# A change to a kernel

A Trainium2 kernel in Tile. Each change is traced through the code before it is run; then its result is given, and at the end why.

## The inputs

From the reference program:

~~~python
D_MODEL = 1024
BATCH = 1
SEQ = 1024
DEPTH = 1
CHUNK = 64
D_MIX = D_MODEL
D_MLSTM = D_MIX // 2
N_MLSTM_HEADS = 4
DH_MLSTM = D_MLSTM // N_MLSTM_HEADS
CONV_W = 4
D_GMLP = D_MIX - D_MLSTM
N_GMLP_GROUPS = 8
DG_GMLP = D_GMLP // N_GMLP_GROUPS
GMLP_BLOCK = 128
D_IN = 4 * D_MLSTM + 2 * N_MLSTM_HEADS + 2 * D_GMLP
N_EXPERT_GROUPS = 4
EXPERTS_PER_GROUP = 8
N_EXPERTS = N_EXPERT_GROUPS * EXPERTS_PER_GROUP
TOP_K = 2
D_FF_EXPERT = 512
MOE_BLOCK = 128
EPS = 1e-6
kernel_name = "hymba_mlstm_gmlp_hiermoe"
_drawn_inputs = setup_inputs
def setup_inputs(seed: int = 0) -> dict:
    key = jax.random.key(seed)
    ks = jax.random.split(key, 20)
    f32 = jnp.float32
    nrm = lambda k, shape, scale: jax.random.normal(k, shape, f32) * scale
    return {
        "x": nrm(ks[0], (BATCH, SEQ, D_MODEL), 1.0),
        "norm1_g": 1.0 + nrm(ks[1], (DEPTH, D_MODEL), 0.02),
        "w_in": nrm(ks[2], (DEPTH, D_MODEL, D_IN), D_MODEL ** -0.5),
        "conv_qk": nrm(ks[3], (DEPTH, CONV_W, 2 * D_MLSTM), CONV_W ** -0.5),
        "b_igate": nrm(ks[4], (DEPTH, N_MLSTM_HEADS), 0.1),
        "b_fgate": jnp.linspace(3.0, 6.0, N_MLSTM_HEADS, dtype=f32)[None, :] + nrm(ks[5], (DEPTH, N_MLSTM_HEADS), 0.1),
        "g_mlstm_out": 1.0 + nrm(ks[6], (DEPTH, D_MLSTM), 0.02),
        "g_gmlp_v": 1.0 + nrm(ks[7], (DEPTH, D_GMLP), 0.02),
        "w_spatial": nrm(ks[8], (DEPTH, N_GMLP_GROUPS, GMLP_BLOCK, GMLP_BLOCK), 0.5 * GMLP_BLOCK ** -0.5),
        "b_spatial": 1.0 + nrm(ks[9], (DEPTH, N_GMLP_GROUPS, GMLP_BLOCK), 0.01),
        "g_gmlp_out": 1.0 + nrm(ks[10], (DEPTH, D_GMLP), 0.02),
        "w_out": nrm(ks[11], (DEPTH, D_MIX, D_MODEL), D_MIX ** -0.5),
        "norm2_g": 1.0 + nrm(ks[12], (DEPTH, D_MODEL), 0.02),
        "w_router_group": nrm(ks[13], (DEPTH, D_MODEL, N_EXPERT_GROUPS), D_MODEL ** -0.5),
        "b_router_group": nrm(ks[14], (DEPTH, N_EXPERT_GROUPS), 0.01),
        "w_router_expert": nrm(ks[15], (DEPTH, D_MODEL, N_EXPERTS), D_MODEL ** -0.5),
        "b_router_expert": nrm(ks[16], (DEPTH, N_EXPERTS), 0.01),
        "w_gate": nrm(ks[17], (DEPTH, N_EXPERTS, D_MODEL, D_FF_EXPERT), D_MODEL ** -0.5),
        "w_up": nrm(ks[18], (DEPTH, N_EXPERTS, D_MODEL, D_FF_EXPERT), D_MODEL ** -0.5),
        "w_down": nrm(ks[19], (DEPTH, N_EXPERTS, D_FF_EXPERT, D_MODEL), D_FF_EXPERT ** -0.5),
        "final_g": 1.0 + nrm(jax.random.fold_in(key, 99), (D_MODEL,), 0.02),
    }
def setup_inputs(seed=0):
    import zlib
    import numpy as np
    out = dict(_drawn_inputs(seed))
    spreads = {}
    factors = {'b_igate': 64.0,
     'g_mlstm_out': 10.359,
     'g_gmlp_v': 51.568,
     'b_spatial': 64.0,
     'g_gmlp_out': 10.788,
     'b_router_group': 24.626,
     'b_router_expert': 21.091,
     'final_g': 8.064,
     'norm2_g': 5.913}
    for name, (base, spread) in spreads.items():
        noise = np.random.default_rng([zlib.crc32(name.encode()), seed]).standard_normal(out[name].shape)
        drawn = base * np.exp(spread * noise) if base else spread * noise
        out[name] = __import__('jax').numpy.asarray(drawn.astype(out[name].dtype))
    for name, factor in factors.items():
        out[name] = (out[name] * factor).astype(out[name].dtype)
    return out
~~~

## The kernel

This version passes the check below. Parts that the changes do not touch are left out, as marked.

~~~python
import math
from contextlib import ExitStack
import concourse.bass as bass
import concourse.tile as tile
from concourse import mybir
from concourse.bass import ds
from concourse._compat import with_exitstack
from concourse.masks import make_identity
F32 = mybir.dt.float32
F32R = mybir.dt.float32r
BF16 = mybir.dt.bfloat16
I32 = mybir.dt.int32
AF = mybir.ActivationFunctionType
OP = mybir.AluOpType
AX = mybir.AxisListType
P = 128
T = 1024
D = 1024
KT = D // P
HALF = 512
NHALF = T // HALF
TT = HALF // P
NH = 4
# ... lines 24 to 27 left out
GW = [412, 412, 412, 410, 410]
G0 = [0, 412, 824, 1236, 1646]
SEG = [("v", 0, 512), ("o", 512, 1024), ("g", 1024, 1032), ("u", 1032, 1544), ("w", 1544, 2056)]
EPS = 1e-6
# ... lines 32 to 38 stand in the diff
@with_exitstack
def trunk_kernel(ctx: ExitStack, tc: tile.TileContext, x, norm1_g, w_in, conv_qk, b_igate, b_fgate,
                 g_mlstm_out, g_gmlp_v, w_spatial, b_spatial, g_gmlp_out, w_out, norm2_g,
                 w_router_group, b_router_group, w_router_expert, b_router_expert,
                 w_gate, w_up, w_down, final_g, out, probe=None):
    nc = tc.nc
    x2 = x.rearrange("b s d -> (b s) d")
    out2 = out.rearrange("b s d -> (b s) d")
# ... lines 47 to 54 stand in the diff
    small = ctx.enter_context(tc.tile_pool(name="small", bufs=2))
    def acc():
        return psum.tile([P, 512], F32, name="acc", bufs=5)
    def sm():
        return psum.tile([P, 512], F32, name="sm", bufs=3)
    def chunk(src, n):
        raw = ring.tile([P, 1024], F32, name="raw")
        if len(src.shape) == 3:
            a, b = src.shape[1], src.shape[2]
            nc.sync.dma_start(raw[:, :n].rearrange("p (a b) -> p a b", a=a), src)
        else:
            nc.sync.dma_start(raw[:, :n], src)
        return raw
    def split(raw, n):
        r = spl.tile([P, 1024], F32R, name="wr")
        l = spl.tile([P, 1024], F32R, name="wl")
        nc.scalar.activation(r[:, :n], raw[:, :n], AF.Copy)
        nc.vector.tensor_tensor(l[:, :n], raw[:, :n], r[:, :n].bitcast(F32), op=OP.subtract)
        return r, l
    def mm3(ps, ar, al, br, bl, first, last):
        nc.tensor.matmul(ps, ar, br, start=first, stop=False)
        nc.tensor.matmul(ps, ar, bl, start=False, stop=False)
        nc.tensor.matmul(ps, al, br, start=False, stop=last)
    def rstd_of(ssq, n, w):
        ms = small.tile([P, w], F32, name=f"ms{w}")
        nc.vector.tensor_scalar(ms, ssq, 1.0 / n, EPS, op0=OP.mult, op1=OP.add)
        rs = small.tile([P, w], F32, name=f"rs{w}")
        nc.gpsimd.tensor_tensor(rs, ms, nhalf[:, :w], op=OP.pow)
        return rs
    ident = const.tile([P, P], F32, name="ident")
# ... lines 85 to 92 stand in the diff
    nc.scalar.dma_start(rows[8:40], conv_qk.rearrange("o i (c p) -> (o i c) p", p=P))
    nc.scalar.dma_start(rows[40:44], g_mlstm_out.rearrange("o (c p) -> (o c) p", p=P))
    nc.scalar.dma_start(rows[44:48], g_gmlp_out.rearrange("o (c p) -> (o c) p", p=P))
    nc.scalar.dma_start(rows[48:56], b_spatial.rearrange("o g t -> (o g) t"))
# ... lines 97 to 109 stand in the diff
    gyc = cols[:, 40:48]
    bsc = cols[:, 48:56]
    bi = const.tile([4, 1], F32, name="bi")
    bf = const.tile([4, 1], F32, name="bf")
    nc.scalar.dma_start(bi, b_igate.rearrange("o h -> h o"))
    nc.scalar.dma_start(bf, b_fgate.rearrange("o h -> h o"))
    brt = const.tile([36, 1], F32, name="brt")
    nc.scalar.dma_start(brt[0:4], b_router_group.rearrange("o h -> h o"))
# ... lines 118 to 126 stand in the diff
    nc.vector.tensor_copy(sel, ident[0:4, 0:4].unsqueeze(2).to_broadcast([4, 4, P]))
    rst = mx.tile([4, HALF], F32, name="rst")
    nc.vector.memset(rst, 1.0)
    nc.vector.memset(rst.rearrange("p (c t) -> p c t", t=P)[:, :, 0:1], 0.0)
    mneg = mx.tile([P, P], F32, name="mneg")
    nc.gpsimd.memset(mneg, 0.0)
    nc.gpsimd.affine_select(mneg, mneg, pattern=[[1, P]], compare_op=OP.is_ge, fill=NEG, base=0,
                            channel_multiplier=-1)
    tri = mx.tile([P, P], F32, name="tri")
    nc.gpsimd.memset(tri, 1.0)
    nc.gpsimd.affine_select(tri, tri, pattern=[[1, P]], compare_op=OP.is_ge, fill=0.0, base=0,
                            channel_multiplier=-1)
# ... lines 139 to 145 stand in the diff
                nc.tensor.transpose(ps[:, g * P:(g + 1) * P], wsr[:, g], ident)
            nc.vector.tensor_tensor(wsT[:, 4 * q:4 * q + 4], ps.rearrange("p (g t) -> p g t", g=4),
                                    tri.unsqueeze(1).to_broadcast([P, 4, P]), op=OP.mult)
    su = const.tile([P, P], BF16, name="su")
    nc.gpsimd.memset(su, 1.0)
    nc.gpsimd.affine_select(su, su, pattern=[[1, P]], compare_op=OP.is_gt, fill=0.0, base=0,
                            channel_multiplier=-1)
    ones = const.tile([P, P], BF16, name="ones")
    nc.vector.memset(ones, 1.0)
    rev = const.tile([P, 8], F32, name="rev")
# ... lines 156 to 161 stand in the diff
    nc.gpsimd.iota(pay[:, :, :, 1], pattern=[[P, T // P], [T, 2]], base=0, channel_multiplier=1)
    nc.gpsimd.memset(pay[:, :, :, 3], 0)
    payf = pay.bitcast(F32)
    slots = dram.tile([POSR * NE, 4], I32, name="slots")
    sent = const.tile([P, NE * 4], I32, name="sent")
    nc.gpsimd.memset(sent, SENT)
    slots3 = slots.rearrange("(b p e) w -> p b (e w)", p=P, e=NE)
    for b in range(POSR // P):
        nc.scalar.dma_start(slots3[:, b], sent)
    od = dram.tile([2 * T, D], F32, name="od")
    halo = mx.tile([P, KT, 3], F32, name="halo")
    nc.vector.memset(halo, 0.0)
    hd = dram.tile([T, D], F32, name="hd")
# ... lines 175 to 208 stand in the diff
            for nm, s0, s1 in SEG:
                b0, b1 = max(a0, s0), min(a1, s1)
                if b0 >= b1:
                    continue
                src = ps[:, b0 - a0:b1 - a0]
                o0, o1 = b0 - s0, b1 - s0
# ... lines 215 to 227 left out
                elif nm == "o":
                    nc.scalar.activation(sg[:, t, o0:o1], src, AF.Sigmoid)
                elif nm == "g":
                    nc.vector.tensor_copy(gt[:, t, o0:o1], src)
# ... lines 232 to 238 stand in the diff
                n = 2 * GW[g]
                raw = chunk(w_in2[:, 2 * c:2 * c + 2, TM0 + G0[g]:TM0 + G0[g] + GW[g]], n)
                r, l = split(raw, n)
# ... lines 242 to 249 left out
        qkT = {}
        def qk(c):
            raw = chunk(w_in2[:, :, QK0 + c * P:QK0 + (c + 1) * P], 1024)
            r, l = split(raw, 1024)
            ps = acc()
            for k in range(KT):
                mm3(ps, r[:, k * P:(k + 1) * P], l[:, k * P:(k + 1) * P], xr[:, k], xl[:, k],
                    k == 0, k == KT - 1)
            pre = mx.tile([P, 3 + HALF], F32, name="pre", bufs=2)
# ... lines 259 to 272 stand in the diff
                nc.tensor.transpose(pi[:4, t * P:(t + 1) * P], gt[:, t, 0:4], ident)
# ... lines 274 to 280 stand in the diff
            nc.vector.scalar_tensor_tensor(na, fr, -1.0, fr, op0=OP.mult, op1=OP.min)
            nc.scalar.activation(na, na, AF.Exp)
            nc.scalar.activation(na, na, AF.Ln, bias=1.0)
            nc.vector.scalar_tensor_tensor(lf, fr, 0.0, na, op0=OP.min, op1=OP.subtract)
            m0 = 0.0 if hf == 0 else mprev[hf - 1]
# ... lines 286 to 303 left out
        def head(h, nm, wi, ac):
# ... lines 305 to 319 left out
            for c in range(TT):
                nc.tensor.transpose(pk[:, c * P:(c + 1) * P], k[:, c * P:(c + 1) * P], ident)
            kw = mx.tile([P, TT, P], F32, name="kw")
            nc.vector.tensor_tensor(kw, c3(pk), dt[:, :, P - 1:P].to_broadcast([P, TT, P]), op=OP.mult)
            pq = sm()
# ... lines 325 to 331 stand in the diff
            for cp in range(TT // 2):
                pu, pn = sm(), sm()
# ... lines 334 to 356 left out
                for j in range(2):
                    c = 2 * cp + j
                    nc.vector.scalar_tensor_tensor(y[:, c, h * P:(h + 1) * P], pn[:, j * 129:j * 129 + P],
                                                   den[:, c:c + 1], sg[:, c, h * P:(h + 1) * P],
# ... lines 361 to 375 stand in the diff
                nc.vector.scalar_tensor_tensor(vg[:, t], vg[:, t], rs, gvb, op0=OP.mult, op1=OP.mult)
            for g in range(NG):
                ps = sm()
                nc.tensor.matmul(ps[:, :TT * DG], wsT[:, g], vg[:, :, g * DG:(g + 1) * DG], start=True, stop=True)
# ... lines 380 to 389 left out
        if hf == 0:
            load_spatial()
        for h in range(NH):
            if h:
                qk(h)
# ... lines 395 to 469 stand in the diff
            nc.vector.tensor_tensor(o, o, t2.to_broadcast([P, TT, w]), op=OP.is_equal)
            return o, top
        eg = soft(lg[:, :, 0:4], 4, "g")
        og, pgt = first(eg, 4, "g")
        pg = red(eg, OP.add, "pg")
# ... lines 475 to 499 stand in the diff
        nc.vector.tensor_tensor(masks[:, t0:t0 + TT], ohs[0], ohs[1], op=OP.add)
        pr_ = sm()
        for t in range(TT):
            o = pr_[:, t * NE:(t + 1) * NE]
# ... lines 504 to 532 stand in the diff
        thr = rt.tile([1, 1, ns], F32, name="thr")
        nc.gpsimd.iota(thr, pattern=[[0, 1], [P, ns]], base=P, channel_multiplier=0,
                       allow_small_or_imprecise_dtypes=True)
        cmp = rt.tile([1, NE, ns], F32, name="cmp")
# ... lines 537 to 542 stand in the diff
        nc.vector.tensor_tensor_scan(cum, on, ex, 0.0, op0=OP.mult, op1=OP.add)
        nc.vector.tensor_copy(nx, cum[:, NE - 1:NE])
        sx = rt.tile([1, MAXX, 1], F32, name="sx")
        nc.gpsimd.iota(sx, pattern=[[1, MAXX], [0, 1]], base=0, channel_multiplier=0,
                       allow_small_or_imprecise_dtypes=True)
# ... lines 548 to 668 stand in the diff
        nc.vector.tensor_tensor(a, a, b, op=OP.add)
        ssq = small.tile([P, 1], F32, name="ssq1")
        nc.scalar.activation(b, a, AF.Square, accum_out=ssq)
        rs = rstd_of(ssq, D, 1)
        nc.vector.scalar_tensor_tensor(c, a, rs, fgb, op0=OP.mult, op1=OP.mult)
# ... lines 674 to 678 left out
def kernel(**inputs):
# ... lines 680 to 686 left out
    for name in _INS:
        a = _np.ascontiguousarray(inputs[name])
        arrays[f"in_{name}_dram"] = a
        args.append(nc.dram_tensor(f"in_{name}_dram", a.shape, _mybir.dt.from_np(a.dtype), kind="ExternalInput").ap())
    for i, (shape, dtype) in enumerate(_OUTS):
        dt = _mybir.dt.from_np(_np.dtype(dtype))
        args.append(nc.dram_tensor(f"out_{i}_dram", shape, dt, kind="ExternalOutput").ap())
# ... lines 694 to 698 left out
~~~

## The check

Each version is built for the chip and then run in the instruction-level simulator with its race detector on. The run must end, and the outputs must be finite and agree with the reference within bounds. A version can fail by a data race, a semaphore race, a deadlock, NaN or inf, wrong values, a read of memory that it has not written, or a refusal by the build. The simulator fills memory that was never written with NaN and refuses most reads of bytes that still belong to an earlier tile. Tile gives a tile its slot at its first write; tiles of one tag take their slots in the order in which the code first writes them, while other ready work may be reordered; a deadlock over slots is found when the kernel is built.

## Change 1, to the kernel above

~~~diff
--- before.py
+++ after.py
@@ -32,7 +32,8 @@
 NE = 32
 FF = 512
 NEG = -1e30
-SPILL = 2
+NSTAT = 2
+NHOT = 2
 MAXX = 16
 POSR = T + P
 SENT = 1 << 20
@@ -47,8 +48,8 @@
     w_in2 = w_in.rearrange("o (k p) e -> p (o k) e", p=P)
     w_out2 = w_out.rearrange("o (k p) e -> p (o k) e", p=P)
     const = ctx.enter_context(tc.tile_pool(name="const", bufs=1))
-    ring = ctx.enter_context(tc.tile_pool(name="ring", bufs=6))
-    spl = ctx.enter_context(tc.tile_pool(name="spl", bufs=3))
+    ring = ctx.enter_context(tc.tile_pool(name="ring", bufs=4))
+    spl = ctx.enter_context(tc.tile_pool(name="spl", bufs=4))
     psum = ctx.enter_context(tc.tile_pool(name="psum", bufs=1, space=bass.MemoryType.PSUM))
     dram = ctx.enter_context(tc.tile_pool(name="dram", bufs=1, space=bass.MemoryType.DRAM))
     rt = ctx.enter_context(tc.tile_pool(name="rt", bufs=1))
@@ -85,8 +86,10 @@
     make_identity(nc, ident)
     nhalf = const.tile([P, 64], F32, name="nhalf")
     nc.gpsimd.memset(nhalf, -0.5)
-    mixer = ctx.enter_context(ExitStack())
-    mx = mixer.enter_context(tc.tile_pool(name="mx", bufs=1))
+    stA = ctx.enter_context(ExitStack())
+    ma = stA.enter_context(tc.tile_pool(name="ma", bufs=1, side="right"))
+    stB = stA.enter_context(ExitStack())
+    mx = stB.enter_context(tc.tile_pool(name="mx", bufs=1, side="right"))
     rows = mx.tile([64, P], F32, name="rows")
     nc.gpsimd.memset(rows, 0.0)
     nc.sync.dma_start(rows[0:8], norm1_g.rearrange("o (c p) -> (o c) p", p=P))
@@ -97,13 +100,12 @@
     xt = {}
     def load_x(hf):
         for t in range(TT):
-            a = mx.tile([P, D], F32, name="xt", bufs=4)
+            a = ma.tile([P, D], F32, name="xt", bufs=4)
             nc.sync.dma_start(a, x2[ds((hf * TT + t) * P, P)])
             xt[hf, t] = a
-    load_x(0)
     pc = sm()
     nc.tensor.transpose(pc[:, :64], rows, ident[:64, :64])
-    cols = mx.tile([P, 64], F32, name="cols")
+    cols = ma.tile([P, 64], F32, name="cols")
     nc.vector.tensor_copy(cols, pc[:, :64])
     g1c = cols[:, 0:8]
     convc = cols[:, 8:40].rearrange("p (i c) -> p i c", i=4)
@@ -118,9 +120,9 @@
     nc.scalar.dma_start(brt[4:36], b_router_expert.rearrange("o h -> h o"))
     gvb = mx.tile([P, 512], F32, name="gvb")
     nc.scalar.dma_start(gvb, g_gmlp_v.to_broadcast([P, 512]))
-    g2b = mx.tile([P, D], F32, name="g2b")
+    g2b = ma.tile([P, D], F32, name="g2b")
     nc.scalar.dma_start(g2b, norm2_g.to_broadcast([P, D]))
-    wr = mx.tile([P, KT, 36], F32, name="wr_")
+    wr = ma.tile([P, KT, 36], F32, name="wr_")
     nc.scalar.dma_start(wr[:, :, 0:4], w_router_group.rearrange("o (k p) e -> p (o k) e", p=P))
     nc.scalar.dma_start(wr[:, :, 4:36], w_router_expert.rearrange("o (k p) e -> p (o k) e", p=P))
     sel = mx.tile([4, 4, P], F32, name="sel")
@@ -139,7 +141,7 @@
     wsT = mx.tile([P, NG, P], F32, name="wsT")
     def load_spatial():
         for q in range(2):
-            wsr = mx.tile([P, 4, P], F32, name="wsr")
+            wsr = ma.tile([P, D], F32, name="junk")[:, :512].rearrange("p (g s) -> p g s", g=4)
             nc.scalar.dma_start(wsr, w_spatial.rearrange("o g t s -> t (o g) s")[:, 4 * q:4 * q + 4])
             ps = sm()
             for g in range(4):
@@ -156,6 +158,18 @@
     nc.gpsimd.iota(rev, pattern=[[-1, 8]], base=8, channel_multiplier=0, allow_small_or_imprecise_dtypes=True)
     ioe = const.tile([P, NE], F32, name="ioe")
     nc.gpsimd.iota(ioe, pattern=[[1, NE]], base=0, channel_multiplier=0, allow_small_or_imprecise_dtypes=True)
+    ioc = const.tile([P, 1], F32, name="ioc")
+    nc.gpsimd.iota(ioc, pattern=[[0, 1]], base=0, channel_multiplier=1, allow_small_or_imprecise_dtypes=True)
+    ecol = const.tile([NE, 1], BF16, name="ecol")
+    nc.vector.tensor_copy(ecol, ioc[:NE])
+    keyr = const.tile([NE, NE], F32, name="keyr")
+    nc.gpsimd.iota(keyr, pattern=[[-1, NE]], base=NE - 1, channel_multiplier=0, allow_small_or_imprecise_dtypes=True)
+    nc.vector.tensor_scalar(keyr[:, 0:NSTAT], keyr[:, 0:NSTAT], 1e6, None, op0=OP.add)
+    keyc = const.tile([NE, 1], F32, name="keyc")
+    nc.vector.tensor_scalar(keyc, ioc[:NE], -1.0, float(NE - 1), op0=OP.mult, op1=OP.add)
+    keyb = const.tile([NE, 1], F32, name="keyb")
+    nc.vector.tensor_scalar(keyb, ioc[:NE], float(NSTAT), 1e6, op0=OP.is_lt, op1=OP.mult)
+    nc.vector.tensor_tensor(keyc, keyc, keyb, op=OP.add)
     masks = const.tile([P, T // P, NE], BF16, name="masks")
     pay = const.tile([P, T // P, 2, 4], I32, name="pay")
     nc.gpsimd.iota(pay[:, :, :, 0], pattern=[[P, T // P], [0, 2]], base=0, channel_multiplier=1)
@@ -175,34 +189,38 @@
     xd = dram.tile([T, D], F32, name="xd")
     Cst = {}
     mprev = {}
-    def transposed(xs, scol):
-        r = mx.tile([P, KT, HALF], F32R, name="xTr")
-        l = mx.tile([P, KT, HALF], F32R, name="xTl")
-        for k in range(KT):
-            ps = sm()
-            for t in range(TT):
-                nc.tensor.transpose(ps[:, t * P:(t + 1) * P], xs[t][:, k * P:(k + 1) * P], ident)
-            nc.scalar.activation(r[:, k], ps, AF.Copy, scale=scol[:, k:k + 1])
-            nc.vector.scalar_tensor_tensor(l[:, k], ps, scol[:, k:k + 1], r[:, k].bitcast(F32),
-                                           op0=OP.mult, op1=OP.subtract)
-        return r, l
-    def half_mixer(hf):
-        xs = []
+    XR = ma.tile([P, KT, HALF], F32R, name="XR")
+    XL = ma.tile([P, KT, HALF], F32R, name="XL")
+    YR = ma.tile([P, 4, HALF], F32R, name="YR")
+    YL = ma.tile([P, 4, HALF], F32R, name="YL")
+    def transposed(xs, k, r, l, sc):
+        ps = sm()
+        for t in range(TT):
+            nc.tensor.transpose(ps[:, t * P:(t + 1) * P], xs[t][:, k * P:(k + 1) * P], ident)
+        nc.scalar.activation(r, ps, AF.Copy, scale=sc)
+        nc.vector.scalar_tensor_tensor(l, ps, sc, r.bitcast(F32), op0=OP.mult, op1=OP.subtract)
+    xns = {}
+    def prep_x(hf):
+        load_x(hf)
+        xns[hf] = []
         for t in range(TT):
             a = xt[hf, t]
-            junk = mx.tile([P, D], F32, name="junk")
+            junk = ma.tile([P, D], F32, name="junk")
             ssq = small.tile([P, 1], F32, name="ssq1")
             nc.scalar.activation(junk, a, AF.Square, accum_out=ssq)
             rs = rstd_of(ssq, D, 1)
             nc.vector.tensor_scalar(a, a, rs, None, op0=OP.mult)
-            xs.append(a)
-        xr, xl = transposed(xs, g1c)
+            xns[hf].append(a)
+    def xT(hf, ks):
+        for k in ks:
+            transposed(xns[hf], k, XR[:, k], XL[:, k], g1c[:, k:k + 1])
+    def half_mixer(hf):
+        xr, xl = XR, XL
         y = mx.tile([P, TT, D], F32, name="y")
         v1 = mx.tile([P, TT, NH, 129], F32, name="v1")
         nc.gpsimd.memset(v1[:, :, :, 128:129], 1.0)
         sg = y[:, :, 0:512]
         u = y[:, :, 512:1024]
-        vg = mx.tile([P, TT, 512], F32, name="vg")
         gt = mx.tile([P, TT, 8], F32, name="gt")
         def evac(ps, g, t):
             a0, a1 = G0[g], G0[g] + GW[g]
@@ -232,7 +250,10 @@
                 elif nm == "u":
                     nc.scalar.activation(u[:, t, o0:o1], src, AF.Gelu_apprx_tanh)
                 else:
-                    nc.scalar.activation(vg[:, t, o0:o1], src, AF.Gelu_apprx_tanh)
+                    if not vgt:
+                        vgt.append(mx.tile([P, TT, 512], F32, name="vg"))
+                    nc.scalar.activation(vgt[0][:, t, o0:o1], src, AF.Gelu_apprx_tanh)
+        vgt = []
         def group(g):
             ps = [acc() for _ in range(TT)]
             for c in range(4):
@@ -259,14 +280,13 @@
             nc.vector.tensor_copy(pre[:, 0:3], halo[:, c])
             nc.scalar.activation(pre[:, 3:], ps, AF.Copy)
             nc.vector.tensor_copy(halo[:, c], pre[:, HALF:HALF + 3])
-            cv = mx.tile([P, HALF], F32, name="cv")
+            cv = mx.tile([P, HALF], F32, name="qT" if c < NH else "kT", bufs=2)
             nc.vector.tensor_scalar(cv, pre[:, 0:HALF], convc[:, 0, c:c + 1], None, op0=OP.mult)
             for i in range(1, 4):
                 nc.vector.scalar_tensor_tensor(cv, pre[:, i:i + HALF], convc[:, i, c:c + 1], cv,
                                                op0=OP.mult, op1=OP.add)
-            q = mx.tile([P, HALF], F32, name="qT" if c < NH else "kT", bufs=2)
-            nc.scalar.activation(q, cv, AF.Silu)
-            qkT[c] = q
+            nc.scalar.activation(cv, cv, AF.Silu)
+            qkT[c] = cv
         def gates():
             pi, pf = sm(), sm()
             for t in range(TT):
@@ -274,7 +294,9 @@
                 nc.tensor.transpose(pf[:4, t * P:(t + 1) * P], gt[:, t, 4:8], ident)
             def row(n):
                 return mx.tile([4, HALF], F32, name=n)
-            ir, fr, na, m, b, wi = [row(n) for n in ("ir", "fr", "na", "m", "b", "wi")]
+            tmp = mx.tile([P, TT, 512], F32, name="vg")
+            ir, fr, na, m = [tmp[:4, n] for n in range(4)]
+            b, wi = row("b"), row("wi")
             lf, nm, a, en = fr, b, ir, na
             nc.vector.tensor_scalar(ir, pi[:4], bi, None, op0=OP.add)
             nc.vector.tensor_scalar(fr, pf[:4], bf, None, op0=OP.add)
@@ -325,7 +347,7 @@
             for c in range(TT):
                 nc.tensor.matmul(pq[:, c * P:(c + 1) * P], k[:, c * P:(c + 1) * P], q[:, c * P:(c + 1) * P],
                                  start=True, stop=True)
-            s = mx.tile([P, TT, P], F32, name="s", bufs=2)
+            s = dt
             nc.vector.scalar_tensor_tensor(s, c3(pq), P ** -0.5, dt, op0=OP.mult, op1=OP.mult)
             den = small.tile([P, TT], F32, name="den")
             nps = []
@@ -361,15 +383,16 @@
                                                    op0=OP.mult, op1=OP.mult)
         def norm_groups(t, c0, ng, w):
             yy = y[:, t, c0:c0 + ng * w].rearrange("p (g e) -> p g e", e=w)
-            sq = mx.tile([P, D], F32, name="junk")[:, :512].rearrange("p (g e) -> p g e", e=w)
+            sq = ma.tile([P, D], F32, name="junk")[:, :512].rearrange("p (g e) -> p g e", e=w)
             nc.scalar.activation(sq, yy, AF.Square)
             ssq = small.tile([P, ng], F32, name=f"ssq{ng}")
             nc.vector.tensor_reduce(ssq, sq, axis=AX.X, op=OP.add)
             rs = rstd_of(ssq, w, ng)
             nc.vector.tensor_tensor(yy, yy, rs.unsqueeze(2).to_broadcast([P, ng, w]), op=OP.mult)
         def gmlp():
+            vg = vgt[0]
             for t in range(TT):
-                junk = mx.tile([P, D], F32, name="junk")
+                junk = ma.tile([P, D], F32, name="junk")
                 ssq = small.tile([P, 1], F32, name="ssq1")
                 nc.scalar.activation(junk[:, :512], vg[:, t], AF.Square, accum_out=ssq)
                 rs = rstd_of(ssq, 512, 1)
@@ -395,75 +418,94 @@
                 qk(NH + h)
             head(h, *gg)
         group(3)
+        for t in range(TT):
+            norm_groups(t, 0, NH, P)
+        for k in range(4):
+            transposed([y[:, t] for t in range(TT)], k, YR[:, k], YL[:, k], gyc[:, k:k + 1])
         group(4)
-        for t in range(TT):
-            norm_groups(t, 0, NH, P)
         gmlp()
         for t in range(TT):
             norm_groups(t, 512, NG, DG)
-        yr, yl = transposed([y[:, t] for t in range(TT)], gyc)
-        hs = [mx.tile([P, D], F32, name="xt", bufs=4) for _ in range(TT)]
+        yk = [(YR[:, k], YL[:, k]) for k in range(4)] + [(XR[:, k], XL[:, k]) for k in range(4, 8)]
+        hs = [ma.tile([P, D], F32, name="xt", bufs=4) for _ in range(TT)]
         for t in range(TT):
             nc.sync.dma_start(hs[t], x2[ds((hf * TT + t) * P, P)])
-        for nh in range(2):
-            ps = [acc() for _ in range(TT)]
+        ps = [acc() for _ in range(TT)]
+        for c in range(4):
+            if c == 2:
+                for k in range(4, 8):
+                    transposed([y[:, t] for t in range(TT)], k, XR[:, k], XL[:, k], gyc[:, k:k + 1])
+            raw = chunk(w_out2[:, 2 * c:2 * c + 2, 0:512], 1024)
+            r, l = split(raw, 1024)
+            for t in range(TT):
+                for j in range(2):
+                    k = 2 * c + j
+                    mm3(ps[t], yk[k][0][:, t * P:(t + 1) * P], yk[k][1][:, t * P:(t + 1) * P],
+                        r[:, j * 512:(j + 1) * 512], l[:, j * 512:(j + 1) * 512], k == 0, k == KT - 1)
+        for t in range(TT):
+            nc.vector.tensor_tensor(hs[t][:, 0:512], ps[t], hs[t][:, 0:512], op=OP.add)
+        if hf + 1 == NHALF:
+            stB.close()
+            prefetch()
+        wo = [split(chunk(w_out2[:, 2 * c:2 * c + 2, 512:1024], 1024), 1024) for c in range(4)]
+        for t in range(TT):
+            po = acc()
             for c in range(4):
-                raw = chunk(w_out2[:, 2 * c:2 * c + 2, nh * 512:(nh + 1) * 512], 1024)
-                r, l = split(raw, 1024)
-                for t in range(TT):
-                    for j in range(2):
-                        k = 2 * c + j
-                        mm3(ps[t], yr[:, k, t * P:(t + 1) * P], yl[:, k, t * P:(t + 1) * P],
-                            r[:, j * 512:(j + 1) * 512], l[:, j * 512:(j + 1) * 512], k == 0, k == KT - 1)
-            for t in range(TT):
-                nc.vector.tensor_tensor(hs[t][:, nh * 512:(nh + 1) * 512], ps[t],
-                                        hs[t][:, nh * 512:(nh + 1) * 512], op=OP.add)
-        for t in range(TT):
-            nc.sync.dma_start(hd[ds((hf * TT + t) * P, P)], hs[t])
+                for j in range(2):
+                    k = 2 * c + j
+                    mm3(po, yk[k][0][:, t * P:(t + 1) * P], yk[k][1][:, t * P:(t + 1) * P],
+                        wo[c][0][:, j * 512:(j + 1) * 512], wo[c][1][:, j * 512:(j + 1) * 512], k == 0, k == KT - 1)
+            nc.vector.tensor_tensor(hs[t][:, 512:1024], po, hs[t][:, 512:1024], op=OP.add)
+            nc.gpsimd.dma_start(hd[ds((hf * TT + t) * P, P)], hs[t])
+            logits(hf * TT + t, hs[t])
+            if hf + 1 == NHALF:
+                route(hf * TT + t, 1)
         if hf + 1 < NHALF:
-            load_x(hf + 1)
-        route(hf, hs)
-        if probe:
-            for t in range(TT):
-                nc.sync.dma_start(probe["h2"][ds((hf * TT + t) * P, P)], hs[t])
-                nc.sync.dma_start(probe["y"][ds((hf * TT + t) * P, P)], y[:, t])
-    def route(hf, hs):
-        lg = mx.tile([P, TT, 36], F32, name="lg")
-        for t in range(TT):
-            junk = mx.tile([P, D], F32, name="junk")
-            ssq = small.tile([P, 1], F32, name="ssq1")
-            nc.scalar.activation(junk, hs[t], AF.Square, accum_out=ssq)
-            rs = rstd_of(ssq, D, 1)
-            nc.vector.scalar_tensor_tensor(hs[t], hs[t], rs, g2b, op0=OP.mult, op1=OP.mult)
-            nc.sync.dma_start(xd[ds((hf * TT + t) * P, P)], hs[t])
-            pl = sm()
-            xk = mx.tile([P, D], F32, name="junk")
-            for q in range(2):
-                ps = sm()
-                for j in range(4):
-                    k = 4 * q + j
-                    nc.tensor.transpose(ps[:, j * P:(j + 1) * P], hs[t][:, k * P:(k + 1) * P], ident)
-                nc.scalar.activation(xk[:, q * 512:(q + 1) * 512], ps, AF.Copy)
-            for k in range(KT):
-                nc.tensor.matmul(pl[:36, 0:P], wr[:, k], xk[:, k * P:(k + 1) * P], start=k == 0, stop=k == KT - 1)
-            lt = mx.tile([36, P], F32, name="lt")
-            nc.vector.tensor_scalar(lt, pl[:36, 0:P], brt, None, op0=OP.add)
-            pt = sm()
-            nc.tensor.transpose(pt[:, :36], lt, ident[:36, :36])
-            nc.vector.tensor_copy(lg[:, t], pt[:, :36])
+            prep_x(hf + 1)
+            xT(hf + 1, range(4))
+            route(hf * TT, TT)
+            xT(hf + 1, range(4, 8))
+    lga = ma.tile([P, T // P, 36], F32, name="lga")
+    def logits(g, h):
+        junk = ma.tile([P, D], F32, name="junk")
+        ssq = small.tile([P, 1], F32, name="ssq1")
+        nc.scalar.activation(junk, h, AF.Square, accum_out=ssq)
+        rs = rstd_of(ssq, D, 1)
+        nc.vector.scalar_tensor_tensor(h, h, rs, g2b, op0=OP.mult, op1=OP.mult)
+        nc.gpsimd.dma_start(xd[ds(g * P, P)], h)
+        pl = sm()
+        xk = ma.tile([P, D], F32, name="junk")
+        for q in range(2):
+            ps = sm()
+            for j in range(4):
+                k = 4 * q + j
+                nc.tensor.transpose(ps[:, j * P:(j + 1) * P], h[:, k * P:(k + 1) * P], ident)
+            nc.scalar.activation(xk[:, q * 512:(q + 1) * 512], ps, AF.Copy)
+        for k in range(KT):
+            nc.tensor.matmul(pl[:36, 0:P], wr[:, k], xk[:, k * P:(k + 1) * P], start=k == 0, stop=k == KT - 1)
+        lt = ma.tile([36, P], F32, name="lt")
+        nc.vector.tensor_scalar(lt, pl[:36, 0:P], brt, None, op0=OP.add)
+        pt = sm()
+        nc.tensor.transpose(pt[:, :36], lt, ident[:36, :36])
+        nc.vector.tensor_copy(lga[:, g], pt[:, :36])
+    scat = []
+    def route(t0, TT):
+        lg = lga[:, t0:t0 + TT]
+        def rtile(shape, dt, name):
+            return rt.tile([P, NHALF * 2] + list(shape[2:]), dt, name=name)[:, :TT]
         def red(a, op, n):
-            o = rt.tile([P, TT, 1], F32, name="r_" + n)
+            o = rtile([P, TT, 1], F32, name="r_" + n)
             nc.vector.tensor_reduce(o, a, axis=AX.X, op=op)
             return o
         def soft(a, w, n):
             mxv = red(a, OP.max, n + "m")
-            e = rt.tile([P, TT, w], F32, name="e_" + n)
+            e = rtile([P, TT, w], F32, name="e_" + n)
             nc.vector.tensor_tensor(e, a, mxv.to_broadcast([P, TT, w]), op=OP.subtract)
             nc.scalar.activation(e, e, AF.Exp)
             return e
         def first(e, w, n):
             top = red(e, OP.max, n + "t")
-            o = rt.tile([P, TT, w], F32, name="o_" + n)
+            o = rtile([P, TT, w], F32, name="o_" + n)
             nc.vector.tensor_tensor(o, e, top.to_broadcast([P, TT, w]), op=OP.is_equal)
             nc.vector.tensor_tensor(o, o, rev[:, 8 - w:].unsqueeze(1).to_broadcast([P, TT, w]), op=OP.mult)
             t2 = red(o, OP.max, n + "f")
@@ -475,25 +517,24 @@
         nc.vector.reciprocal(pg, pg)
         nc.vector.tensor_tensor(pg, pg, pgt, op=OP.mult)
         le4 = lg[:, :, 4:36].rearrange("p t (g e) -> p t g e", g=4)
-        pr = rt.tile([P, TT, 4, 8], F32, name="pr")
+        pr = rtile([P, TT, 4, 8], F32, name="pr")
         nc.vector.tensor_tensor(pr, le4, og.unsqueeze(3).to_broadcast([P, TT, 4, 8]), op=OP.mult)
-        le = rt.tile([P, TT, 8], F32, name="le")
+        le = rtile([P, TT, 8], F32, name="le")
         nc.vector.tensor_reduce(le, pr.rearrange("p t g e -> p t e g"), axis=AX.X, op=OP.add)
         e8 = soft(le, 8, "e")
         o1, p1 = first(e8, 8, "a")
-        e8b = rt.tile([P, TT, 8], F32, name="e8b")
+        e8b = rtile([P, TT, 8], F32, name="e8b")
         nc.vector.scalar_tensor_tensor(e8b, o1, -2.0, e8, op0=OP.mult, op1=OP.add)
         o2, p2 = first(e8b, 8, "b")
-        ws = rt.tile([P, TT, 1], F32, name="ws")
+        ws = rtile([P, TT, 1], F32, name="ws")
         nc.vector.tensor_tensor(ws, p1, p2, op=OP.add)
         nc.vector.reciprocal(ws, ws)
         nc.vector.tensor_tensor(ws, ws, pg, op=OP.mult)
-        t0 = hf * TT
         nc.vector.tensor_tensor(payf[:, t0:t0 + TT, 0, 2:3], p1, ws, op=OP.mult)
         nc.vector.tensor_tensor(payf[:, t0:t0 + TT, 1, 2:3], p2, ws, op=OP.mult)
         ohs = []
         for o in (o1, o2):
-            oh = rt.tile([P, TT, 4, 8], F32, name="oh%d" % len(ohs))
+            oh = rtile([P, TT, 4, 8], F32, name="oh%d" % len(ohs))
             nc.vector.tensor_tensor(oh, og.unsqueeze(3).to_broadcast([P, TT, 4, 8]),
                                     o.unsqueeze(2).to_broadcast([P, TT, 4, 8]), op=OP.mult)
             ohs.append(oh.rearrange("p t g e -> p t (g e)"))
@@ -504,29 +545,52 @@
             for b in range(t0 + t):
                 nc.tensor.matmul(o, ones, masks[:, b], start=b == 0, stop=False)
             nc.tensor.matmul(o, su, masks[:, t0 + t], start=t0 + t == 0, stop=True)
-        val = rt.tile([P, TT, NE], F32, name="val")
+        val = rtile([P, TT, NE], F32, name="val")
         nc.vector.scalar_tensor_tensor(val, pr_[:, :TT * NE].rearrange("p (t e) -> p t e", e=NE), float(NE),
                                        ioe.unsqueeze(1).to_broadcast([P, TT, NE]), op0=OP.mult, op1=OP.add)
-        idx = const.tile([P, TT, 2], I32, name=f"idx{hf}")
+        idx = const.tile([P, TT, 2], I32, name=f"idx{t0}")
         for c in range(2):
-            pv = rt.tile([P, TT, NE], F32, name="pv")
+            pv = rtile([P, TT, NE], F32, name="pv")
             nc.vector.tensor_tensor(pv, val, ohs[c], op=OP.mult)
             nc.vector.tensor_copy(idx[:, :, c:c + 1], red(pv, OP.add, "ix"))
         for t in range(TT):
             for c in range(2):
-                nc.gpsimd.indirect_dma_start(
+                st = nc.gpsimd.indirect_dma_start(
                     out=slots, out_offset=bass.IndirectOffsetOnAxis(ap=idx[:, t, c:c + 1], axis=0),
                     in_=pay[:, t0 + t, c], in_offset=None)
+                for o in scat:
+                    tc.declare_no_dep(st.ins, o.ins, reason="every pair has a slot of its own")
+                scat.append(st)
     zcol = const.tile([4, 1], F32, name="zcol")
     nc.vector.memset(zcol, 0.0)
-    for hf in range(NHALF):
-        half_mixer(hf)
     nx = rt.tile([1, 1], I32, name="nx")
     tab = rt.tile([1, 2, MAXX], I32, name="tab")
+    perm = rt.tile([1, NE], I32, name="perm")
     def block_list():
         pc_ = sm()
         for b in range(T // P):
-            nc.tensor.matmul(pc_[:1, :NE], ones[:, 0:1], masks[:, b], start=b == 0, stop=b == T // P - 1)
+            nc.tensor.matmul(pc_[:NE, :NE], ones[:, :NE], masks[:, b], start=b == 0, stop=b == T // P - 1)
+        for b in range(T // P):
+            nc.tensor.matmul(pc_[:NE, NE:NE + 1], masks[:, b], ones[:, :1], start=b == 0, stop=b == T // P - 1)
+        key = rt.tile([NE, NE], F32, name="key")
+        nc.vector.scalar_tensor_tensor(key, pc_[:NE, :NE], float(NE), keyr, op0=OP.mult, op1=OP.add)
+        kc = rt.tile([NE, 1], F32, name="kc")
+        nc.vector.scalar_tensor_tensor(kc, pc_[:NE, NE:NE + 1], float(NE), keyc, op0=OP.mult, op1=OP.add)
+        rk = rt.tile([NE, 1], F32, name="rk")
+        gt_ = rt.tile([NE, NE], F32, name="gt_")
+        nc.vector.tensor_tensor(gt_, key, kc.to_broadcast([NE, NE]), op=OP.is_gt)
+        nc.vector.tensor_reduce(rk, gt_, axis=AX.X, op=OP.add)
+        oh = rt.tile([NE, NE], BF16, name="ohp")
+        nc.vector.tensor_scalar(oh, ioe[:NE], rk, None, op0=OP.is_equal)
+        nc.tensor.matmul(pc_[:1, 64:64 + NE], ecol, oh, start=True, stop=True)
+        nc.vector.tensor_copy(perm, pc_[:1, 64:64 + NE])
+        pr2 = sm()
+        rrow = rt.tile([1, NE], F32, name="rrow")
+        nc.tensor.transpose(pr2[:1, :NE], rk, ident[:NE, :NE])
+        nc.vector.tensor_copy(rrow, pr2[:1, :NE])
+        hot = rt.tile([1, NE], F32, name="hot")
+        nc.vector.tensor_scalar(hot, rrow, float(NSTAT), None, op0=OP.is_ge)
+        nc.vector.scalar_tensor_tensor(hot, rrow, float(NSTAT + NHOT), hot, op0=OP.is_lt, op1=OP.mult)
         cnt = rt.tile([1, NE, 1], F32, name="cnt")
         nc.vector.tensor_copy(cnt[:, :, 0], pc_[:1, :NE])
         ns = T // P - 1
@@ -537,6 +601,8 @@
         nc.vector.tensor_tensor(cmp, cnt.to_broadcast([1, NE, ns]), thr.to_broadcast([1, NE, ns]), op=OP.is_gt)
         ex = rt.tile([1, NE], F32, name="ex")
         nc.vector.tensor_reduce(ex, cmp, axis=AX.X, op=OP.add)
+        nc.vector.tensor_tensor(ex, ex, hot, op=OP.subtract)
+        nc.vector.tensor_scalar(ex, ex, 0.0, None, op0=OP.max)
         cum = rt.tile([1, NE], F32, name="cum")
         on = rt.tile([1, NE], F32, name="on")
         nc.vector.memset(on, 1.0)
@@ -548,121 +614,160 @@
         past = rt.tile([1, MAXX, NE], F32, name="past")
         nc.vector.tensor_tensor(past, cum.unsqueeze(1).to_broadcast([1, MAXX, NE]),
                                 sx.to_broadcast([1, MAXX, NE]), op=OP.is_le)
-        es = rt.tile([1, MAXX], F32, name="es")
+        es = rt.tile([1, MAXX, 1], F32, name="es")
         nc.vector.tensor_reduce(es, past, axis=AX.X, op=OP.add)
-        bad = rt.tile([1, MAXX], F32, name="bad")
-        nc.vector.tensor_scalar(bad, es, float(NE), float(T), op0=OP.is_ge, op1=OP.mult)
-        nc.vector.tensor_scalar(tab[:, 0], es, float(NE - 1), None, op0=OP.min)
+        nc.vector.tensor_scalar(es, es, float(NE - 1), None, op0=OP.min)
+        nc.vector.tensor_copy(tab[:, 0], es[:, :, 0])
         nc.vector.tensor_tensor(past, past, ex.unsqueeze(1).to_broadcast([1, MAXX, NE]), op=OP.mult)
         bs = rt.tile([1, MAXX], F32, name="bs")
         nc.vector.tensor_reduce(bs, past, axis=AX.X, op=OP.add)
         nc.vector.tensor_tensor(bs, sx[:, :, 0], bs, op=OP.subtract)
+        nc.vector.tensor_tensor(past, es.to_broadcast([1, MAXX, NE]),
+                                ioe[:1].unsqueeze(1).to_broadcast([1, MAXX, NE]), op=OP.is_equal)
+        nc.vector.tensor_tensor(past, past, hot.unsqueeze(1).to_broadcast([1, MAXX, NE]), op=OP.mult)
+        hs_ = rt.tile([1, MAXX], F32, name="hs_")
+        nc.vector.tensor_reduce(hs_, past, axis=AX.X, op=OP.add)
+        nc.vector.tensor_tensor(bs, bs, hs_, op=OP.add)
         nc.vector.tensor_scalar(bs, bs, float(P), float(P), op0=OP.mult, op1=OP.add)
-        nc.vector.tensor_tensor(bs, bs, bad, op=OP.max)
+        nc.vector.tensor_scalar(bs, bs, float(T), None, op0=OP.min)
         nc.vector.tensor_copy(tab[:, 1], bs)
+    wg4 = w_gate.rearrange("o e (k p) f -> (o e) p k f", p=P)
+    wu4 = w_up.rearrange("o e (k p) f -> (o e) p k f", p=P)
+    wd4 = w_down.rearrange("o e (k p) f -> (o e) p k f", p=P)
+    R1, R2, R3 = 4, 18, 5
+    rings = {1: ring}
+    cnt_ = [0]
+    def slot():
+        c = cnt_[0] % (R1 + R2 + R3)
+        cnt_[0] += 1
+        return rings[1 if c < R1 else 2 if c < R1 + R2 else 3].tile([P, 1024], F32, name="raw")
+    def wchunk(src):
+        raw = slot()
+        nc.sync.dma_start(raw.rearrange("p (a b) -> p a b", a=src.shape[1]), src)
+        return raw
+    def sources(e):
+        src = [w4[e] if isinstance(e, int) else w4[ds(e, 1)].rearrange("o p k f -> p (o k) f")
+               for w4 in (wg4, wu4, wd4)]
+        return [z[:, 2 * c:2 * c + 2] for z in src[:2] for c in range(4)] + [src[2][:, k:k + 1] for k in range(4)]
+    early = [z for e in range(NSTAT) for z in sources(e)]
+    ready = []
+    def prefetch():
+        rings[2] = ctx.enter_context(tc.tile_pool(name="ring2", bufs=R2, reuse_waits="tile"))
+        while len(ready) < R1 + R2 and early:
+            ready.append(wchunk(early.pop(0)))
+    prep_x(0)
+    xT(0, range(8))
+    for hf in range(NHALF):
+        half_mixer(hf)
     block_list()
-    mixer.close()
-    mo = ctx.enter_context(tc.tile_pool(name="mo", bufs=2))
+    stA.close()
+    mo = ctx.enter_context(tc.tile_pool(name="mo", bufs=2, side="right", reuse_waits="tile"))
     xes = [mo.tile([P, D], F32, name=f"xe{i}", bufs=1) for i in range(3)]
     for a in xes:
         nc.gpsimd.memset(a, 0.0)
-    sl = mo.tile([P, NE, 4], I32, name="sl", bufs=1)
-    nc.sync.dma_start(sl, slots3[:, 0].rearrange("p (e w) -> p e w", w=4))
-    slf = sl.bitcast(F32)
-    wg4 = w_gate.rearrange("o e (k p) f -> (o e) p k f", p=P)
-    wu4 = w_up.rearrange("o e (k p) f -> (o e) p k f", p=P)
-    wd4 = w_down.rearrange("o e (k p) f -> (o e) p k f", p=P)
-    ring2 = ctx.enter_context(tc.tile_pool(name="ring2", bufs=14))
-    cnt_ = [0]
-    def wchunk(src):
-        cnt_[0] += 1
-        pool = ring if cnt_[0] % 20 < 6 else ring2
-        raw = pool.tile([P, 1024], F32, name="raw")
-        a = src.shape[1]
-        nc.sync.dma_start(raw.rearrange("p (a b) -> p a b", a=a), src)
-        return raw
-    def wsrc(w4, e):
-        if isinstance(e, int):
-            return w4[e]
-        return w4[ds(e, 1)].rearrange("o p k f -> p (o k) f")
-    def gather(i, ti):
-        a = xes[i % 3]
+    rings[3] = ctx.enter_context(tc.tile_pool(name="ring3", bufs=R3, reuse_waits="tile"))
+    slots5 = slots.rearrange("(b e) w -> b e w", e=NE)
+    ngat = [0]
+    def fetch(e, base):
+        sx_ = mo.tile([P, 1, 4], I32, name="sx_", bufs=6)
+        if isinstance(base, int):
+            nc.sync.dma_start(sx_, slots5[base:base + P, ds(e, 1)])
+        else:
+            nc.sync.dma_start(sx_, slots5[ds(base, P), ds(e, 1)])
+        a = xes[ngat[0] % 3]
+        ngat[0] += 1
         nc.gpsimd.indirect_dma_start(out=a, out_offset=None, in_=xd,
-                                     in_offset=bass.IndirectOffsetOnAxis(ap=ti, axis=0),
+                                     in_offset=bass.IndirectOffsetOnAxis(ap=sx_[:, 0, 0:1], axis=0),
                                      bounds_check=T - 1, oob_is_err=False)
-        return a
+        return a, sx_[:, 0, 1:2], sx_.bitcast(F32)[:, 0, 2:3]
     def split_ps(ps, r, l):
         nc.scalar.activation(r, ps, AF.Copy)
         nc.vector.tensor_tensor(l, ps, r.bitcast(F32), op=OP.subtract)
-    def expert(e, xe, pi, wc):
-        xr = mo.tile([P, KT, P], F32R, name="xer")
-        xl = mo.tile([P, KT, P], F32R, name="xel")
-        for q in range(2):
+    def expert(raws, blks):
+        xs = []
+        for xe, _, _ in blks:
+            xr = mo.tile([P, KT, P], F32R, name="xer")
+            xl = mo.tile([P, KT, P], F32R, name="xel")
+            for q in range(2):
+                ps = sm()
+                for j in range(4):
+                    k = 4 * q + j
+                    nc.tensor.transpose(ps[:, j * P:(j + 1) * P], xe[:, k * P:(k + 1) * P], ident)
+                split_ps(ps.rearrange("p (k t) -> p k t", t=P), xr[:, 4 * q:4 * q + 4], xl[:, 4 * q:4 * q + 4])
+            xs.append((xr, xl))
+        gu = []
+        for m in range(2):
+            ps = [acc() for _ in blks]
+            for c in range(4):
+                r, l = split(raws[4 * m + c], 1024)
+                for b in range(len(blks)):
+                    for j in range(2):
+                        k = 2 * c + j
+                        mm3(ps[b], xs[b][0][:, k], xs[b][1][:, k], r[:, j * 512:(j + 1) * 512],
+                            l[:, j * 512:(j + 1) * 512], k == 0, k == KT - 1)
+            gu.append(ps)
+        hs = []
+        for b in range(len(blks)):
+            hid = mo.tile([P, FF], F32, name="hid")
+            nc.scalar.activation(hid, gu[0][b], AF.Silu)
+            nc.vector.tensor_tensor(hid, hid, gu[1][b], op=OP.mult)
+            hr = mo.tile([P, 4, P], F32R, name="hr")
+            hl = mo.tile([P, 4, P], F32R, name="hl")
             ps = sm()
             for j in range(4):
-                k = 4 * q + j
-                nc.tensor.transpose(ps[:, j * P:(j + 1) * P], xe[:, k * P:(k + 1) * P], ident)
-            split_ps(ps.rearrange("p (k t) -> p k t", t=P), xr[:, 4 * q:4 * q + 4], xl[:, 4 * q:4 * q + 4])
-        gu = []
-        for w4 in (wg4, wu4):
-            src = wsrc(w4, e)
-            ps = acc()
-            for c in range(4):
-                r, l = split(wchunk(src[:, 2 * c:2 * c + 2]), 1024)
-                for j in range(2):
-                    k = 2 * c + j
-                    mm3(ps, xr[:, k], xl[:, k], r[:, j * 512:(j + 1) * 512], l[:, j * 512:(j + 1) * 512],
-                        k == 0, k == KT - 1)
-            gu.append(ps)
-        hid = mo.tile([P, FF], F32, name="hid")
-        nc.scalar.activation(hid, gu[0], AF.Silu)
-        nc.vector.tensor_tensor(hid, hid, gu[1], op=OP.mult)
-        hr = mo.tile([P, 4, P], F32R, name="hr")
-        hl = mo.tile([P, 4, P], F32R, name="hl")
-        ps = sm()
-        for j in range(4):
-            nc.tensor.transpose(ps[:, j * P:(j + 1) * P], hid[:, j * P:(j + 1) * P], ident)
-        split_ps(ps.rearrange("p (k t) -> p k t", t=P), hr, hl)
-        yo = mo.tile([P, D], F32, name="yo")
-        src = wsrc(wd4, e)
-        pd = [acc(), acc()]
+                nc.tensor.transpose(ps[:, j * P:(j + 1) * P], hid[:, j * P:(j + 1) * P], ident)
+            split_ps(ps.rearrange("p (k t) -> p k t", t=P), hr, hl)
+            hs.append((hr, hl))
+        pd = [[acc(), acc()] for _ in blks]
         for k in range(4):
-            r, l = split(wchunk(src[:, k:k + 1]), 1024)
+            r, l = split(raws[8 + k], 1024)
+            for b in range(len(blks)):
+                for nh in range(2):
+                    mm3(pd[b][nh], hs[b][0][:, k], hs[b][1][:, k], r[:, nh * 512:(nh + 1) * 512],
+                        l[:, nh * 512:(nh + 1) * 512], k == 0, k == 3)
+        for b, (_, pi, wc) in enumerate(blks):
+            yo = mo.tile([P, D], F32, name="yo")
             for nh in range(2):
-                mm3(pd[nh], hr[:, k], hl[:, k], r[:, nh * 512:(nh + 1) * 512], l[:, nh * 512:(nh + 1) * 512],
-                    k == 0, k == 3)
-        nc.scalar.activation(yo[:, :512], pd[0], AF.Copy, scale=wc)
-        nc.vector.tensor_scalar(yo[:, 512:], pd[1], wc, None, op0=OP.mult)
-        nc.gpsimd.indirect_dma_start(out=od, out_offset=bass.IndirectOffsetOnAxis(ap=pi, axis=0),
-                                     in_=yo, in_offset=None, bounds_check=2 * T - 1, oob_is_err=False)
-    slots5 = slots.rearrange("(b e) w -> b e w", e=NE)
-    def extra(i, ei, bi_):
-        sx_ = mo.tile([P, 1, 4], I32, name="sx_")
-        nc.sync.dma_start(sx_, slots5[ds(bi_, P), ds(ei, 1)])
-        xe = gather(i, sx_[:, 0, 0:1])
-        expert(ei, xe, sx_[:, 0, 1:2], sx_.bitcast(F32)[:, 0, 2:3])
-    def regs(i):
-        ei = nc.values_load(tab[0:1, 0, i], engines=(mybir.EngineType.SP,), min_val=0, max_val=NE - 1,
-                            skip_runtime_bounds_check_because="clamped where it is made")
-        bi_ = nc.values_load(tab[0:1, 1, i], engines=(mybir.EngineType.SP,), min_val=0, max_val=T,
-                             skip_runtime_bounds_check_because="clamped where it is made")
-        return ei, bi_
-    xn = [gather(0, sl[:, 0, 0:1]), gather(1, sl[:, 1, 0:1])]
-    for e in range(NE):
-        if e + 2 < NE:
-            xn.append(gather(e + 2, sl[:, e + 2, 0:1]))
-        expert(e, xn[e], sl[:, e, 1:2], slf[:, e, 2:3])
-    for s in range(SPILL):
-        extra(NE + s, *regs(slice(s, s + 1)))
+                nc.scalar.activation(yo[:, nh * 512:(nh + 1) * 512], pd[b][nh], AF.Copy, scale=wc)
+            st = nc.gpsimd.indirect_dma_start(out=od, out_offset=bass.IndirectOffsetOnAxis(ap=pi, axis=0),
+                                              in_=yo, in_offset=None, bounds_check=2 * T - 1, oob_is_err=False)
+            for o in outs:
+                tc.declare_no_dep(st.ins, o.ins, reason="every pair has a row of its own")
+            outs.append(st)
+    outs = []
+    def reg(ap, hi):
+        return nc.values_load(ap, engines=(mybir.EngineType.SP,), min_val=0, max_val=hi,
+                              skip_runtime_bounds_check_because="clamped where it is made")
+    blks, ids = {}, {}
+    def ahead(p):
+        if p >= NE:
+            return
+        ids[p] = p if p < NSTAT else reg(perm[0:1, p:p + 1], NE - 1)
+        blks[p] = [fetch(ids[p], 0)]
+        if NSTAT <= p < NSTAT + NHOT:
+            blks[p].append(fetch(ids[p], P))
+    ahead(0)
+    ahead(1)
+    for p in range(NE):
+        ahead(p + 2)
+        if p >= NSTAT:
+            early.extend(sources(ids[p]))
+        while early:
+            ready.append(wchunk(early.pop(0)))
+        expert(ready[:12], blks[p])
+        del ready[:12]
+    fgb = mo.tile([P, D], F32, name="fgb", bufs=1)
+    nc.scalar.dma_start(fgb, final_g.rearrange("(o d) -> o d", o=1).to_broadcast([P, D]))
+    fin = [slot() for _ in range(T // P)]
+    for t in range(T // P):
+        nc.sync.dma_start(fin[t], hd[ds(t * P, P)])
     nreg = nc.values_load(nx[0:1, 0:1], min_val=0, max_val=MAXX,
                           skip_runtime_bounds_check_because="a sum of 32 counts over 128 rows of 2048")
-    with tc.For_i(SPILL, nreg, 1) as i:
-        extra(0, *regs(ds(i, 1)))
-    fgb = mo.tile([P, D], F32, name="fgb", bufs=1)
-    nc.scalar.dma_start(fgb, final_g.rearrange("(o d) -> o d", o=1).to_broadcast([P, D]))
+    with tc.For_i(0, nreg, 1) as i:
+        ei = reg(tab[0:1, 0, ds(i, 1)], NE - 1)
+        expert([wchunk(z) for z in sources(ei)], [fetch(ei, reg(tab[0:1, 1, ds(i, 1)], T))])
     for t in range(T // P):
-        a, b, c = [mo.tile([P, D], F32, name=n) for n in ("fa", "fb", "fc")]
-        nc.sync.dma_start(a, hd[ds(t * P, P)])
+        a, b, c = fin[t], slot(), slot()
         nc.sync.dma_start(b, od[ds(t * P, P)])
         nc.sync.dma_start(c, od[ds(T + t * P, P)])
         nc.vector.tensor_tensor(b, b, c, op=OP.add)
~~~

### Trace

1. The diff, hunk by hunk.
 - Constants: `SPILL` becomes `NSTAT = 2` and `NHOT = 2`.
 - Pools: `ring` goes from 6 to 4 slots, `spl` from 3 to 4 per tag. The mixer pool becomes `ma` and `mx`, both on the right side.
 - `load_x`, `cols`, `g2b`, `wr` and `wsr` move to `ma`; `wsr` becomes a view of tag `junk`.
 - New constants `ioc`, `ecol`, `keyr`, `keyc`, `keyb`.
 - `XR/XL/YR/YL` are single buffers; `transposed` works per k; `prep_x` and `xT` are new.
 - Tag `vg` is shared by gate rows and gMLP values; `cv` is in place in `qT`/`kT`; `s = dt`.
 - Output projection's two column halves are written out, with `stB.close()`, `prefetch()`, `wo`, `logits` per tile and, in the last half, `route` per tile.
 - `block_list` ranks experts into `perm` and subtracts `hot`.
 - MoE: `slot()` over `ring`, `ring2` and `ring3`; `fetch`, `expert` over one or two blocks, `declare_no_dep`, and a final loop from 0.

2. Ranking. `pc_[:NE, :NE]` is ones transposed times masks, so column e holds count(e) on every row. Column NE holds count(row). Each group ends before the next start flag in that bank, and cleared bits leave the data in place, as the Trainium skill's PSUM page states. The key is 32·count + 31 − e, plus 1e6 for e < 2. The largest is below 1.07e6, exact in fp32, and no two are equal. `perm[r]` sums e·[rk = r], with e ≤ 31 exact in bf16. Experts 0 and 1 take ranks 0 and 1 in either order, and `ids[p] = p` for p < 2 covers both. Correct.

3. Overflow blocks. Suppose a hot expert has 300 rows: `ex` = 2, minus 1 = 1. Its static blocks are bases 0 and 128; the loop's base is (0 + 1)·128 + 128 = 256. With 100 rows, `ex` is max(−1, 0) = 0. A non-hot expert starts at base 128. Bases clamp at 1024, and 1024 + 128 = `POSR`. Closed.

4. Are the `declare_no_dep` scatters racing? Each (token, choice) has its own position in `slots`, and its own row in `od`; a sentinel row index exceeds `bounds_check`. The rows are disjoint, so those edges are not needed.

5. Tag `vg`. `tmp` in `gates` is written before the heads; `vgt[0]` is first written in `group(3)`, since segment w starts at 1544, inside 1236–1646. `group(3)` follows the heads, so earlier readers of `tmp` precede it in code. Could `mprev` be a view of `m`? Lines 286 to 303 are left out. In the old code `m` was one slot and half 1 read `mprev[0]` while making its own `m`, so a view would already have blocked there. `s = dt` overwrites `dt` after `kw` read it; whether lines 334 to 356 read `dt` again is not shown.

6. `XR` and `XL`. The transposes of y at `c == 2` write k 4 to 7 after every `xr` reader in the groups and `qk`. `xT(1, range(4))` comes after the last `po` matmul in code. These are one tile each, so the accesses are ordered as ordinary hazards.

7. Space at `prefetch`, in bytes per partition, tiles padded to 32.
 - `const`: about 3,264. `rt`: about 8,352. `small`, printed tags: 640.
 - `ring` 16,384 and `spl` 32,768.
 - `ma`: `xt` 16,384, `cols` 256, `g2b` 4,096, `wr_` 1,152, `junk` 4,096, `XR`+`XL` 32,768, `YR`+`YL` 16,384, `lga` 1,152, `lt` 512; total 76,800.
 - `ring2`: 18 × 4,096 = 73,728.
 The sum is 211,936 against about 212,800 (about 208 KiB). It fits by about 1 KiB on printed lines. The MoE phase is 3,264 + 8,352 + 640 + 49,152 + 73,728 + 20,480 + `mo` 53,440 = 209,056, which fits too. The mixer phase cannot be totalled because of left-out tiles.

8. Are any `mx` tiles read after `stB.close()`? `yk` is in `ma`; `logits` reads `wr`, `g2b`, `ident`, `brt`; `route` reads `lga` and constants. None is in `mx`.

9. Slots of `ring` around `prefetch`. `rings = {1: ring}`, and `slot()` does `rings[1 if c < R1 ...].tile([P, 1024], F32, name="raw")` with `R1 = 4`. `cnt_[0]` starts at 0, so calls c = 0, 1, 2, 3 take tiles from `ring`, tag `raw`; c = 4 to 21 take `ring2`. `early` holds 2 × 12 = 24 sources, so the loop runs to 22. `wchunk` writes each tile at once with `nc.sync.dma_start`. All four `ring` slots are then filled by expert weights.

10. Who reads those four? Only `expert(ready[:12], blks[p])` at p = 0, through `split(raws[4 * m + c], 1024)`, far later in the code. A slot frees only after all of its tile's accessors.

11. What does the code ask of `ring` between? Immediately after, `wo = [split(chunk(w_out2[...])...)...]` runs four `chunk` calls, each `ring.tile([P, 1024], F32, name="raw")`: same pool, same tag, `bufs=4`. In half 0 there is no prefetch, so the four `wo` chunks reuse slots whose splits came earlier. In half 1 the preceding sequence on the tag is: four first-half chunks, four prefetched tiles P0 to P3, then W0 to W3. W0's first write must wait for P0's release, that is for expert 0's first split.

12. Could that split run early, since other ready work may be reordered? It writes a `wr` and a `wl` tile from `spl`. On tag `wr` the code writes wo's four tiles before expert 0's first, and tiles of one tag are first written in code order. The `wr` tile for W0 is written by `nc.scalar.activation(r[:, :n], raw[:, :n], AF.Copy)`, which reads W0's chunk. So the chain is: W0's DMA waits for P0's release; P0's release needs expert 0's split; that split's `wr` comes after W0's `wr`; W0's `wr` needs W0's DMA. It closes on itself.

13. Does something cut the cycle? Raising `spl` to 4 gives wo's four pairs room but does not let expert 0 overtake them. `reuse_waits="tile"` is on `ring2` and `ring3`, not `ring`. If P0 to P3 were written after W0 to W3 the cycle would vanish, but the code calls `prefetch()` before `wo`, and first writes on a tag follow the code. The cycle depends neither on data nor on timing.

14. Weighing. The slot cycle on `ring`/`raw` at half 1 is certain on every schedule and is found while the kernel is built. The narrow space total is the only earlier rival, and it fits on the printed lines; the `dt` reuse could only matter to values in a run that this cycle prevents. The forecast is a deadlock over slots: prefetched expert weights fill all four `ring` slots before the second half of the output projection has loaded its own chunks.

Verdict before the run: it deadlocks (chance of passing: 5 in 100).

### Result

The version deadlocked.

~~~text
DeadlockException: Deadlock detected!
Tile raw_4015 (needed by I-4016, InstDMACopy from kernel.py::65) is waiting for a slot of tag 'raw' (without tag= or offset=, a tile's tag is its name) of pool 'ring' (bufs=4); all of that tag's slots are held by raw_3971, raw_3973, raw_3975, raw_3977.
If the tiles on a line above must be live at the same time, raise bufs= for their tag or give some of them another tag.
  line 799, in kernel: with _tile.TileContext(nc) as tc:
~~~

## Trying a fix

Steps 9 to 12 found this: `raw_4015`, first written by I-4016 in `chunk`, is W0; the holders `raw_3971`, `raw_3973`, `raw_3975` and `raw_3977` are P0 to P3. Writing all `wo` chunks before `prefetch()` removes the backward wait. A separate gather-buffer fault is mended too.

~~~diff
--- before.py
+++ after.py
@@ -445,8 +445,8 @@
         for t in range(TT):
             nc.vector.tensor_tensor(hs[t][:, 0:512], ps[t], hs[t][:, 0:512], op=OP.add)
+        wo = [split(chunk(w_out2[:, 2 * c:2 * c + 2, 512:1024], 1024), 1024) for c in range(4)]
         if hf + 1 == NHALF:
             stB.close()
             prefetch()
-        wo = [split(chunk(w_out2[:, 2 * c:2 * c + 2, 512:1024], 1024), 1024) for c in range(4)]
         for t in range(TT):
             po = acc()
@@ -635,5 +635,5 @@
     wu4 = w_up.rearrange("o e (k p) f -> (o e) p k f", p=P)
     wd4 = w_down.rearrange("o e (k p) f -> (o e) p k f", p=P)
-    R1, R2, R3 = 4, 18, 5
+    R1, R2, R3 = 4, 18, 3
     rings = {1: ring}
     cnt_ = [0]
@@ -663,5 +663,5 @@
     stA.close()
     mo = ctx.enter_context(tc.tile_pool(name="mo", bufs=2, side="right", reuse_waits="tile"))
-    xes = [mo.tile([P, D], F32, name=f"xe{i}", bufs=1) for i in range(3)]
+    xes = [mo.tile([P, D], F32, name=f"xe{i}", bufs=1) for i in range(5)]
     for a in xes:
         nc.gpsimd.memset(a, 0.0)
@@ -675,5 +675,5 @@
         else:
             nc.sync.dma_start(sx_, slots5[ds(base, P), ds(e, 1)])
-        a = xes[ngat[0] % 3]
+        a = xes[ngat[0] % len(xes)]
         ngat[0] += 1
         nc.gpsimd.indirect_dma_start(out=a, out_offset=None, in_=xd,
~~~

W0 to W3 free their slots through their own splits, so P0 to P3 can follow. Separately, `ahead(2)` makes gather 3 overwrite `xes[0]` before expert 0 reads it; up to five gathers are live, hence five buffers. Two fewer `ring3` slots repay their 8,192 bytes, and 25 weight slots still cover the 24 live chunks. Space and the unordered scatters remain risks. Chance of passing: 69 in 100.

The patched version passed the check.

The pass confirms the swap of `wo` and `prefetch()`, though the patched version was not run on a chip. It cures the fault. No run tested the five gather buffers alone, so the wrong values they prevent are recounted from the code and not proven. Given up are two `ring3` slots and the place of `prefetch()` before `wo` in the code.

## Why change 1 failed

The deciding rule stands with the check: tiles of one tag are first written in code order. Before the change, no expert weight was requested until every projection chunk had been split, so no chunk queued behind a later reader.

The gather buffers follow another rule: a buffer taken in rotation holds its rows only if the rotation is at least as long as the span from write to last read. Before the change each expert had one gather, made at most two experts ahead, and three buffers sufficed. Now `ahead(2)` makes gathers 2 and 3 before expert 0 runs. Tile keeps that code order, so no race results; if the expert of rank 2 has more than 128 rows, the rest replace rows of expert 0. At `p = 1`, `ahead(3)` puts gather 4, the first block of rank 3, in `xes[1]` before expert 1 runs, so any row of that expert replaces a row there.

On a chip. The build stops while the instructions are being ordered, so no program exists and nothing reaches a chip.

The trace in hindsight. Steps 9 to 12 decided it and hold: 24 sources, 22 prefetched, the first four in `ring`, then `wo` asking for the same tag. The sums in step 7 recount correctly on printed lines, 211,936 and 209,056 bytes. The mixer phase, and the doubts over `mprev` and `dt` in step 5, rest on left-out lines; the patched version leaves those places as they were, and its pass shows no fault there.

One fault was missed. Step 14 weighs only space and `dt` beside the deadlock, while the failing code takes `xes[ngat[0] % 3]` and lets gather 3 land in `xe0` before `expert` runs at p = 0. It lies behind the deadlock, and no run showed it alone.

To carry over. When a prefetch borrows slots of a pool and tag that nearer work still uses, list the tag's first writes in code order and check that no later request in that list which has to wait for a borrowed slot must be met before that slot's tile gets its last reader. Where buffers are taken in rotation, count the most that are live at once.
